# A change to a kernel

A Trainium2 kernel in raw Bass. Each change is traced through the code before it is run; then its result is given, and at the end why.

## The inputs

From the reference program:

~~~python
D_MODEL = 1024
BATCH = 1
SEQ = 512
DEPTH = 1
HEAD_DIM = 64
N_HEADS_A = 8
N_KV_A = 2
N_HEADS_B = 8
N_KV_B = 2
WIDTH_A = N_HEADS_A * HEAD_DIM
WIDTH_B = N_HEADS_B * HEAD_DIM
MIX_WIDTH = WIDTH_A + WIDTH_B
Q_BLOCK = 128
WINDOW = 128
GRID_W = 64
ROPE_THETA = 10000.0
EPS = 1e-6
D_FF = ((8 * D_MODEL + 3 * 256 - 1) // (3 * 256)) * 256
IN_COLS = (N_HEADS_A + 2 * N_KV_A + N_HEADS_B + 2 * N_KV_B) * HEAD_DIM
SPLITS = tuple(int(s) for s in np.cumsum([WIDTH_A, N_KV_A * HEAD_DIM, N_KV_A * HEAD_DIM,
                                           WIDTH_B, N_KV_B * HEAD_DIM])[:])
PLE_DIM = 256
D_POOL = D_MODEL // 2
POOL_WINDOWS = (2, 4, 8, 16)
N_POOL_GROUPS = len(POOL_WINDOWS)
POOL_GROUP_DIM = D_POOL // N_POOL_GROUPS
SB_HEADS = 8
SB_HEAD_DIM = 64
D_SB = SB_HEADS * SB_HEAD_DIM
D_FF_2 = ((8 * D_MODEL // 3 + 255) // 256) * 256
D_IN = D_POOL + 3 * D_SB + 2 * D_MODEL
RMS_EPS = 1e-6
_drawn_inputs = setup_inputs
def setup_inputs(seed=0):
    out = dict(first_inputs(seed))
    for name, value in second_inputs(seed + 1).items():
        if name != "x":
            out[name + "_2"] = value
    return out
def setup_inputs(seed=0):
    import zlib
    import numpy as np
    out = dict(_drawn_inputs(seed))
    spreads = {}
    factors = {'sink_b': 8.0,
     'norm_mix_2': 7.882,
     'pool_scale_2': 8.0,
     'norm_ffn_2': 19.236,
     'norm_ple_2': 64.0,
     'norm_final_2': 7.431,
     'p_2': 3.765,
     'w_ple_gate_2': 5.641,
     'w_ple_proj_2': 3.772}
    for name, (base, spread) in spreads.items():
        noise = np.random.default_rng([zlib.crc32(name.encode()), seed]).standard_normal(out[name].shape)
        drawn = base * np.exp(spread * noise) if base else spread * noise
        out[name] = __import__('jax').numpy.asarray(drawn.astype(out[name].dtype))
    for name, factor in factors.items():
        out[name] = (out[name] * factor).astype(out[name].dtype)
    return out
~~~

## The kernel

This version passes the check below. Parts that the changes do not touch are left out, as marked.

~~~python
D = 1024
S = 512
P = 128
KD = D // P
FF = 2816
KF = FF // P
HD = 64
NH = 8
NB = S // P
EPS = 1e-6
SCALE = HD ** -0.5
POOL_WINDOWS = (2, 4, 8, 16)
PADW = 16
RAW = 2048
NEG = -3.0e38
DOWN_TILES = KF // 2
UNITS_IN1, UNITS_OUT1 = 6, 4
UNITS_FF, UNITS_DOWN = 2 * (KF // 2), 2 * KD
UNITS_IN2, UNITS_BRANCH, UNITS_OUT2 = 16, 2, 4
U_IN1 = 0
U_OUT1 = U_IN1 + UNITS_IN1
U_FF1 = U_OUT1 + UNITS_OUT1
U_DOWN1 = U_FF1 + UNITS_FF
U_IN2 = U_DOWN1 + UNITS_DOWN
U_BRA = U_IN2 + UNITS_IN2
U_BRB = U_BRA + UNITS_BRANCH
U_OUT2 = U_BRB + UNITS_BRANCH
U_FF2 = U_OUT2 + UNITS_OUT2
U_DOWN2 = U_FF2 + UNITS_FF
# ... lines 30 to 40 stand in the diff
GAIN_W = [KD] * 8 + [4] * 3
GAIN_AT = {n: sum(GAIN_W[:i]) for i, n in enumerate(GAINS)}
G_QN = sum(GAIN_W)
G_KN = G_QN + 1
G_QROT, G_KROT = G_QN + 2, G_QN + 3
G_SINK = G_QN + 4
G_COLS = G_SINK + NH
C_ID, C_ONE, C_TRI, C_NEG1, C_SMASK = (P * i for i in range(5))
C_INVC = 5 * P
C1_AT = C_INVC + 4 * PADW
C_HONE, C_MASK = C1_AT, C1_AT + 2 * P
C_COSA, C_SINA, C_COSB, C_SINB = (C1_AT + 4 * P + S * i for i in range(4))
C_COLS = C_SINB + S
SINK_AT = 3 * P
ORDER1 = [5, 4, 0, 10, 1, 2, 6, 3, 7, 8, 9, 11]
LATE1 = 9
LATE_BANKS = (7, 6, 7)
LATE_PARTS = {0: (9, 0, 8), 2: (10, 0, 4), 4: (10, 4, 8), 6: (11, 0, 4), 8: (11, 4, 8)}
LATE_ROPE, LATE_TR, LATE_V = {8: (2, 3, 3, 4), 9: (4, 5, 6, 6), 10: (7, 8, 8, 9)}, 23, 25
V1 = [5, 11]
SPREAD_AFTER = {4: 0, 5: 1, 6: 2, 7: 3}
NORMED = [4, 0, 1, 2, 3]
ROPED = [c for c in ORDER1 if c not in V1]
HEAD_ROWS = [HD * (r // HD) + HD // 4 * (r % HD // 32) + (r % 16 if r % 32 < 16 else HD // 2 + r % 16) for r in range(P)]
PARTNER = [(r + 16) % 32 for r in range(32)]
ORDER2 = [*range(8, 12), *range(4, 8), *range(12, 16), *range(0, 4), *range(16, 32)]
STEPS = [(0, 2 * c + n, b, 0, NB) for c in range(NH // 2) for b in range(NB) for n in range(2)] + [
    (1, 2 * c + n, b, max(b - 1, 0), min(b + 2, NB)) for c in range(NH // 2) for b in range(NB) for n in range(2)]
def build(nc, xT, x, pT, weights, gains, consts, out):
    import concourse.bass as bass
    from concourse import mybir
    from contextlib import ExitStack
    f32, f32r = mybir.dt.float32, mybir.dt.float32r
    ACT = mybir.ActivationFunctionType
    ALU = mybir.AluOpType
    AX = mybir.AxisListType
    ctx = ExitStack()
    with ctx:
        def sb(name, shape, dt=f32, stack=ctx):
            return stack.enter_context(nc.sbuf_tensor(name, shape, dt))
        def sem(name):
            return ctx.enter_context(nc.semaphore(name))
        sb("first_row", [P, 224])
        X = sb("X", [P, KD, S])
        with ExitStack() as landing:
            w_raw = [sb(f"w_raw{i}", [P, RAW], stack=landing) for i in range(SLOTS)]
# ... lines 87 to 100 left out
        ones = sb("ones", [P, P])
# ... lines 102 to 111 left out
        sqsum = sb("sqsum", [P, S])
# ... lines 113 to 175 left out
        ps = ctx.enter_context(nc.psum_tensor("ps", [P, 8, S], f32))
# ... lines 177 to 196 left out
        ysq_ready, hsum_done, hvar_ready, hguess_ready, hroot_ready, hwide_ready, hspread, v_ready = (
            sem(n) for n in ("ysq_ready", "hsum_done", "hvar_ready", "hguess_ready",
                             "hroot_ready", "hwide_ready", "hspread", "v_ready"))
        vtr_done, roped, keys_ready = sem("vtr_done"), sem("roped"), sem("keys_ready")
        masks_ready, s_done, nmax_ready, exp_done, pn_ready, tr_done, pt_ready, av_done, ot_ready = (
            sem(n) for n in ("masks_ready", "scores_done", "negmax_ready", "exp_done", "prob_normed", "transposed",
                             "pt_ready", "av_done", "ot_ready"))
        z_done, ln_done, sp_ready, sp_masked, cum_done, a_done, av2_done, ob_ready = (
            sem(n) for n in ("z_done", "ln_done", "sp_ready", "sp_masked", "cum_done", "a_done", "av2_done", "ob_ready"))
        c2_ready, sp_hi, sp_lo = sem("c2_ready"), sem("sp_hi"), sem("sp_lo")
        v2tr_done, v2_ready = sem("v2tr_done"), sem("v2_ready")
        pooled, pl_hi_ready, pl_lo_ready = sem("pooled"), sem("pl_hi_ready"), sem("pl_lo_ready")
        ya_ready, ya_hi, ya_lo, yb_hi, yb_lo = (sem(n) for n in ("ya_ready", "ya_hi", "ya_lo", "yb_hi", "yb_lo"))
        sink_ready = sem("sink_ready")
        sig_ready, merged, m_hi_ready, m_lo_ready = (sem(n) for n in ("sig_ready", "merged", "m_hi_ready", "m_lo_ready"))
        x_new = [sem(f"x_new{i}") for i in range(3)]
        silu_ready, prod_ready, prod_hi, prod_lo = (
            sem(n) for n in ("silu_ready", "prod_ready", "prod_hi_ready", "prod_lo_ready"))
        half_done, half_in, half_added = sem("half_done"), sem("half_in"), sem("half_added")
        x_scaled, last_scaled, turned = sem("x_scaled"), sem("last_scaled"), sem("turned")
        out_ready, out_act, out_stored = sem("out_ready"), sem("out_act"), sem("out_stored")
        class Count:
            def __init__(self, sem, base=0):
                self.sem, self.base = sem, base
            def __call__(self, n):
                return self.sem, self.base + n
        NORM_EVENTS = ("squares",
                       "summed",
                       "total",
                       "var",
                       "guess",
                       "root",
                       "factor",
                       "f32",
                       "hi",
                       "lo")
        norm_sems = {e: sem("norm_" + e) for e in NORM_EVENTS}
        norm_counts = dict.fromkeys(NORM_EVENTS, 0)
        class Norm:
            def __init__(self, n, kind, before):
                self.n, self.before = n, before
                self.r_bank, self.ss_bank = R_BANK, SS_BANK
                (self.squares, self.summed, self.total, self.var, self.guess, self.root, self.factor, self.f32,
                 self.hi, self.lo) = (Count(norm_sems[e], norm_counts[e]) for e in NORM_EVENTS)
                self.kind = kind
# ... lines 242 to 248 stand in the diff
                    norm_counts[e] += (0 if kind == "late" and e in ("squares", "summed") else n if e == "squares" else self.sums if e == "summed" else
                                       n_f32 if e == "f32" else
                                       (n if kind in ("split", "late", "wide") else 0) if e in ("hi", "lo") else
                                       0 if kind == "wide" and e in ("root", "factor") else 1)
        norms = []
        for n, kind in ((KD, "late"), (4, "split"), (4, "split"), (KD, "added"), (KD, "wide"), (KD, "added"),
                        (KD, "wide"), (KD, "wide"), (KD, "wide"), (KD, "final")):
            norms.append(Norm(n, kind, norms[-1] if norms else None))
        (n_mix_pre, n_group_a, n_group_b, n_mix_post, n_ffn_pre, n_ffn_post, n_mix2, n_ffn2, n_ple,
         n_final) = norms
        n_group_a.r_bank = n_group_a.ss_bank = n_mix_pre.r_bank = n_mix_pre.ss_bank = n_group_b.ss_bank = SIDE_BANK
        PHASES = [("in1", 12, "A", 3, 1), ("out1", KD, "A", 4, 1), ("plep", 4, "A", 4, 1), ("ff1", 2 * KF, "D", 4, 1),
                  ("down1", KD, "A", 2, 2), ("plel", 4, "A", 4, 1), ("in2", 32, "D", 4, 1),
                  ("bra", KD, "D", 4, 1), ("brb", KD, "D", 4, 1), ("out2", KD, "D", 4, 1),
                  ("ff2", 2 * KF, "D", 4, 1), ("down2", KD, "D", 2, 2), ("pleg", KD, "D", 4, 1)]
        PLEG_BANKS = (2, 3, 0, 1, 6, 7, 2, 3)
        GROUP, EVAC, BEFORE, BASE, BANK = {}, {}, {}, {}, {}
        counts, groups, users = {"A": 0, "D": 0}, 0, {}
        for phase, n, engines, banks, parts in PHASES:
            BASE[phase] = (groups, counts["A"], counts["D"])
            for j in range(n):
                e = engines[j % len(engines)]
                groups += parts
                counts[e] += 1
                GROUP[phase, j] = groups
                EVAC[phase, j] = (e, counts[e])
                bank = j + 2 if phase in ("ff1", "in2") and 4 <= j < 6 else j % banks
                if phase == "in1" and j >= LATE1:
                    bank = LATE_BANKS[j - LATE1]
                if phase == "in2" and j >= 14:
                    bank = j - 8 if j < 16 else 7 if j % 4 == 1 else 6
                if phase == "pleg":
                    bank = PLEG_BANKS[j]
                BANK[phase, j] = bank
                BEFORE[phase, j] = users.get(bank) if bank < 4 or phase == "in2" and j in (14, 15) else None
                users[bank] = (e, counts[e])
        USED = []
        for phase, n, engines, banks, parts in PHASES:
            if phase in ("plep", "plel"):
                continue
            per = {"bra": 4, "brb": 4}.get(phase, 2)
            if parts == 2:
                USED += [g for j in range(n) for g in (GROUP[phase, j] - 1, GROUP[phase, j])]
            else:
                USED += [GROUP[phase, j + per - 1] for j in range(0, n, per)]
# ... lines 294 to 327 left out
        def quarter(t, q):
            return t[:, q * RAW // 4:(q + 1) * RAW // 4]
        def tiles_of(u):
            if U_DOWN1 <= u < U_IN2 or U_DOWN2 <= u < U_PLEG:
                return DOWN_TILES
            return 16
        @block.sync
        def _(sp):
            def load(u):
                slot, width = u % SLOTS, tiles_of(u) * P
                if u >= SLOTS:
                    sp.wait_ge(group_done, USED[u - SLOTS])
                if u == U_OUT1 + 2:
                    sp.wait_ge(av_done, NH)
                sp.dma_start(w_raw[slot][:, 0:width], weights[u, :, 0:width]).then_inc(raw_landed[slot], 16)
            for i, (k0, k1) in enumerate(X_PARTS):
                sp.dma_start(X[:, k0:k1, :], xT[k0 * P:k1 * P, :].rearrange("(k p) s -> p k s", p=P)
                             ).then_inc(x_landed[i], 16)
                if i != 1:
                    q = max(i - 1, 0)
                    sp.dma_start(quarter(w_raw[0], q), quarter(weights[0], q)).then_inc(first_landed[q], 16)
            load(1)
            sp.dma_start(c1[:, :], consts[:, C1_AT:]).then_inc(c1_landed, 16)
            load(2)
            for b in range(NB):
                sp.dma_start(x_rows[:, b * D:(b + 1) * D], x[b * P:(b + 1) * P, :]).then_inc(rows_landed[b], 16)
            for u in range(3, U_OUT1 + SLOTS):
                load(u)
            sp.wait_ge(s_done, 32)
            sp.dma_start(wp_raw[:, :], weights[N_UNITS, :, :]).then_inc(wp_landed, 16)
            for u in range(U_OUT1 + SLOTS, N_UNITS):
                load(u)
                if u == U_IN2 + SLOTS - 1:
                    sp.dma_start(E2[:, 0, 0:3 * P], consts[:, C_TRI:C_TRI + 3 * P]).then_inc(c2_landed, 16)
                    sp.dma_start(inv_count[:, :], consts[:, C_INVC:C_INVC + 4 * PADW]).then_inc(c2_landed, 16)
                if u == U_IN2 + SLOTS:
                    sp.wait_ge(*n_mix2.total(1))
                    sp.dma_start(wq_raw[:, :], weights[N_UNITS + 1, :, 0:4 * P]).then_inc(wq_landed, 16)
            for n, (b, part) in enumerate(((0, 0), (0, 1), (2, 0), (2, 1))):
                sp.wait_ge(out_act, n + 1)
                sp.dma_start(*store(b, part)).then_inc(out_stored, 16)
                sp.wait_ge(out_ready, n + 1)
                sp.dma_start(*store(b + 1, part)).then_inc(out_stored, 16)
            sp.wait_ge(out_stored, 16 * 2 * NB)
        @block.gpsimd
# ... lines 373 to 378 stand in the diff
                nc.gpsimd.memset(sqsum[:, :], 0.0).then_inc(nm.summed.sem, 1)
                for j in range(nm.sums - 1):
                    pool.wait_ge(*nm.squares(j + 1))
                    pool.wait_ge(*nm.summed(j + 1))
                    nc.gpsimd.tensor_tensor(sqsum[:, :], sqsum[:, :], sq[:, j % 2, :], ALU.add
                                            ).then_inc(nm.summed.sem, 1)
            def zero_masked(t):
                for at in (0, 512, 896, 1024):
                    v = t[:, at:at + P]
                    last = nc.gpsimd.affine_select(out=v, in_=v, compare_op=ALU.is_gt, fill=0.0, base=0,
                                                   pattern=[[1, P]], channel_multiplier=-1)
                return last
            for nm in norms[1:7]:
                sum_squares(nm)
            for h in range(NH):
                pool.wait_ge(sp_ready, h + 1)
                zero_masked(E2[:, h % 2, :]).then_inc(sp_masked, 1)
            for nm in norms[7:]:
                sum_squares(nm)
        @block.tensor
        def _(pe):
            def mm(out, lhsT, rhs, start=True, stop=True, loose=False):
                return nc.tensor.matmul(out, lhsT, rhs, start=start, stop=stop, skip_group_check=loose)
            def three(bank, slot, t, hi, lo, start, stop):
                whi = (wp_hi if slot is None else w_hi[slot])[:, t * P:(t + 1) * P]
                wlo = (wp_lo if slot is None else w_lo[slot])[:, t * P:(t + 1) * P]
                mm(ps[:, bank, :], whi, hi, start, False)
                mm(ps[:, bank, :], whi, lo, False, False)
                return mm(ps[:, bank, :], wlo, hi, False, stop)
            def wait_bank(phase, j):
                if BEFORE[phase, j]:
                    e, n = BEFORE[phase, j]
                    pe.wait_ge(evac_act if e == "A" else evac_dve, n)
            def group(slot, t0, ks, bank, hi, lo, start=True, stop=True, ready=None, hooks={}):
                for n, k in enumerate(ks):
                    if n in hooks:
                        hooks[n]()
                    if ready is not None:
                        pe.wait_ge(ready[0], ready[1] + k + 1)
                    last = three(bank, slot, t0 + n, hi[:, k, :], lo[:, k, :], start and n == 0,
                                 stop and n == len(ks) - 1)
                last.then_inc(group_done, 1)
            def first_units(phase, u, units, ks, hi, lo, readies, before={}, per=2):
                for n, (k, ready) in enumerate(zip(ks, readies)):
                    if n in before:
                        before[n]()
                    pe.wait_ge(*ready)
                    for j in range(per * units):
                        if n == 0:
                            wait_bank(phase, j)
                        if phase == "in1":
                            pe.wait_ge(first_lo, n // 2 + 1)
                        elif n == 0 and j % per == 0:
                            pe.wait_ge(lo_ready, u + j // per)
                        tile = 2 * n + j if phase == "in1" else j % per * len(ks) + n
                        last = three(BANK[phase, j], (u + j // per) % SLOTS, tile, hi[:, k, :], lo[:, k, :],
                                     n == 0, n == len(ks) - 1)
                        if n == len(ks) - 1:
                            last.then_inc(group_done, 1)
            def parts_of(count):
                return [count(k + 1) for k in KS]
            def unit(phase, u, j0, nchunks, ks, hi, lo, after=None, hooks={}):
                pe.wait_ge(lo_ready, u)
                for c in range(nchunks):
                    wait_bank(phase, j0 + c)
                    group(u % SLOTS, c * len(ks), ks, BANK[phase, j0 + c], hi, lo, hooks=hooks.get(j0 + c, {}))
                    if after:
                        after(j0 + c)
            def total(nm):
                for src, ready, n in ((sqsum[:, :], nm.summed, nm.n), (sq[:, (nm.n - 1) % 2, :], nm.squares, nm.n)):
                    pe.wait_ge(*ready(n))
                    for b in range(NB):
                        last = mm(ps[:, nm.ss_bank, b * P:(b + 1) * P], src[:, b * P:(b + 1) * P], ones[:, :],
# ... lines 452 to 462 stand in the diff
            def spread(out, b):
                return nc.tensor.transpose(out, stat[:, 3, b:b + 1].to_broadcast([P, P]), ident[:, :])
            def spread_heads(n):
                pe.wait_ge(hwide_ready, n + 1)
                if n == 0:
                    pe.wait_ge(v_ready, 1)
                elif n < len(NORMED) - 1:
                    pe.wait_ge(roped, ROPED.index(NORMED[n - 1]) + 1)
                else:
                    pe.wait_ge(hvar_ready, len(NORMED))
                for b in range(NB):
                    last = nc.tensor.transpose(ps[:, spread_bank(n), b * P:(b + 1) * P],
                                               rt[:, 2 + n % 2, b * P:(b + 1) * P], ident[:, :])
                last.then_inc(hspread, 1)
            def factor(nm):
                pe.wait_ge(*nm.root(1))
                if nm.before is not None:
                    pe.wait_ge(*nm.before.factor_used)
                for b in range(NB):
                    last = spread(ps[:, nm.r_bank, b * P:(b + 1) * P], b)
                last.then_inc(nm.factor.sem, 1)
            KS = range(KD)
            def item(j):
                c = ORDER1[j]
                if c in V1:
                    if j == 0:
                        pe.wait_ge(c0_landed, 32)
                    pe.wait_ge(evac_act, EVAC["in1", j][1])
                    for b in range(NB):
                        last = nc.tensor.transpose(ps[:, vee_bank(j), b * P:(b + 1) * P],
                                                   y_of(j)[:, b * P:(b + 1) * P], ident[:, :])
                    last.then_inc(vtr_done, 1)
                    return
                if c in NORMED:
                    n = NORMED.index(c)
                    if n:
                        pe.wait_ge(hvar_ready, n)
                    else:
                        pe.wait_ge(c1_landed, 16)
                    pe.wait_ge(ysq_ready, n + 1)
                    at = C_HONE - C1_AT
                    for b in range(NB):
                        o = 8 * n + 2 * b
                        last = mm(ps[:, HSUM_BANK, o:o + 2], ysq[:, n % 2, b * P:(b + 1) * P], c1[:, at:at + P:HD],
                                  n == 0 and b == 0, True, loose=True)
                    last.then_inc(hsum_done, 1)
            def scores(t):
                if t >= 32:
                    return
                kind, h, b, k0, k1 = STEPS[2 * t]
# ... lines 513 to 517 left out
                if kind == 0 and b == 0:
                    pe.wait_ge(roped, roped_upto(ORDER1.index(c)))
                    pe.wait_ge(keys_ready, 1)
                if kind and b == 0:
                    pe.wait_ge(roped, max(roped_upto(ORDER1.index(6 + c)), roped_upto(ORDER1.index(10))))
# ... lines 523 to 525 left out
                q, k = (QA, KA) if kind == 0 else (QB, KB)
                w = (k1 - k0) * P
                at = SINK_AT - w if kind else 0
                if kind:
                    pe.wait_ge(sink_ready, 2 * (t - 16) + 2)
                if kind:
                    for n in range(2):
                        bank = ps[:, (2 * t + n) % 4, at:at + w].rearrange("p (j c) -> p j c", c=P)
                        if k1 - k0 == 3:
                            mm(bank[:, 0:3:2, :], ident_r[:, :], mask_r[:, :, :], True, False, loose=True)
                        elif b:
                            mm(bank[:, 0, :], ident_r[:, :], mask_r[:, 0, :], True, False, loose=True)
                        else:
                            mm(bank[:, 1, :], ident_r[:, :], mask_r[:, 1, :], True, False, loose=True)
                for n in range(2):
                    r = slice(HD * n, HD * n + HD)
                    last = mm(ps[:, (2 * t + n) % 4, at:at + w], q[r, c, b * P:(b + 1) * P],
                              k[r, (c // 2 + n) % 2, k0 * P:k1 * P], kind == 0, True, loose=True)
# ... lines 544 to 546 left out
            for _ in range(WARM):
                mm(ps[:, SIDE_BANK, 0:P], zeros, zeros)
# ... lines 549 to 560 left out
            def late_part(j, k0, k1):
                u = j // 2
                if k0 == 0:
                    if j == 9:
                        pe.wait_ge(*n_mix_pre.factor_used)
                    elif j == 10:
                        pe.wait_ge(lo_ready, u)
                        pe.wait_ge(roped, ROPED.index(NORMED[-1]) + 1)
                    else:
                        pe.wait_ge(evac_act, EVAC["in1", 9][1])
                for k in range(k0, k1):
                    last = three(BANK["in1", j], u % SLOTS, j % 2 * KD + k, h_hi[:, k, :], h_lo[:, k, :],
                                 k == 0, k == KD - 1)
                if k1 == KD:
                    last.then_inc(group_done, 1)
            pe.wait_ge(v_ready, 1)
            def weighted(c, n):
                if n == 0:
                    if c == NH - 1:
                        pe.wait_ge(pt_ready, 64)
                    elif c:
                        pe.wait_ge(ot_ready, c)
                    else:
                        pe.wait_ge(evac_act, EVAC["in1", 10][1])
                    pe.wait_ge(pt_ready, 8 * (c + 1))
                order = ([(kb, 0, NB) for kb in range(NB)] if 2 * c < NH else
                         [(1, 0, 3), (0, 0, 2), (2, 1, 4), (3, 2, 4)])
                kb, q0, q1 = order[n]
                for g in (2 * c, 2 * c + 1):
                    r, v, kv = HD * (g % 2), (VA if g < NH else VB), (g % NH) // 4
                    part = mm(ps[r:r + HD, out_bank(c), q0 * P:q1 * P], v[:, kb, kv * HD:(kv + 1) * HD],
                              PT_slots[g % 4][:, kb, q0 * P:q1 * P], n == 0, n == len(order) - 1, loose=True)
                if n == len(order) - 1:
                    part.then_inc(av_done, 1)
            pe.wait_ge(masks_ready, 2)
            for s, (kind, h, b, k0, k1) in enumerate(STEPS):
                if s and s % 2 == 0:
                    scores(s // 2 + 1)
                if s in LATE_PARTS:
                    late_part(*LATE_PARTS[s])
                if s == 0:
                    spread_heads(len(NORMED) - 1)
                if s == 1:
                    pe.wait_ge(roped, ROPED.index(NORMED[-2]) + 1)
                if s >= 10 and s % 2 == 0:
                    weighted((s - 10) // 8, (s - 10) % 8 // 2)
                if s == LATE_TR:
                    item(11)
                pe.wait_ge(pn_ready, s + 1)
                if s >= 2:
                    pe.wait_ge(pt_ready, s - 1)
                for kb in range(k0, k1):
# ... lines 613 to 626 stand in the diff
            def total_group_b():
                sum_part(n_group_b, 2)
                sum_part(n_group_b, 3)
            first_units("out1", U_OUT1, 2, KS, h_hi, h_lo,
                        [nm.lo(k + 1) for nm in (n_group_a, n_group_b) for k in range(4)],
                        {1: total_group_b, 2: lambda: factor(n_group_b)})
            for u in range(2, UNITS_OUT1):
                unit("out1", U_OUT1 + u, 2 * u, 2, KS, h_hi, h_lo)
            def ple_early(j0, j1):
                pe.wait_ge(p_lo_ready, 1)
                pe.wait_ge(wp_lo_ready, 1)
                for j in range(j0, j1):
                    wait_bank("plep", j)
                    group(None, 2 * j, range(2), BANK["plep", j], p_hi, p_lo)
            def ple_late(j):
                pe.wait_ge(wl_lo_ready, 1)
                wait_bank("plel", j)
                for k in range(2):
                    whi, wlo = (wl[:, j, part, k * P:(k + 1) * P] for part in range(2))
                    bank = ps[:, BANK["plel", j], :]
                    mm(bank, whi, p_hi[:, k, :], k == 0, False)
                    mm(bank, whi, p_lo[:, k, :], False, False)
                    last = mm(bank, wlo, p_hi[:, k, :], False, k == 1)
                last.then_inc(group_done, 1)
            def ffn(phase, down, u_ff, u_down, nm, mids0, wide):
                if wide:
                    first_units(phase, u_ff, 2, KS, h_hi, h_lo, parts_of(nm.lo), {KD - 1: lambda: wide_total(nm)})
                else:
                    first_units(phase, u_ff, 1, KS, h_hi, h_lo, parts_of(nm.lo))
                    unit(phase, u_ff + 1, 2, 2, KS, h_hi, h_lo, hooks={2: {3: lambda: wide_total(nm)}})
                for u in range(2, UNITS_FF):
                    unit(phase, u_ff + u, 2 * u, 2, KS, h_hi, h_lo)
                for j in range(KD):
                    wait_bank(down, j)
                    for part in range(2):
                        u = u_down + 2 * j + part
                        pe.wait_ge(lo_ready, u)
                        group(u % SLOTS, 0, range(part * DOWN_TILES, (part + 1) * DOWN_TILES), j % 2, mid_hi, mid_lo,
                              part == 0, part == 1, (prod_lo, mids0) if j == 0 else None)
            total(n_mix_post)
            ple_early(0, 2)
            factor(n_mix_post)
            ple_early(2, 4)
            ffn("ff1", "down1", U_FF1, U_DOWN1, n_ffn_pre, 0, True)
            ple_late(0)
            total(n_ffn_post)
# ... lines 673 to 688 left out
            def pool_map(i, bank):
# ... lines 690 to 692 left out
                mm(ps[:, bank, :], wq_hi[:, wt], pl_hi[:, i, :], True, False)
                mm(ps[:, bank, :], wq_hi[:, wt], pl_lo[:, i, :], False, False)
                mm(ps[:, bank, :], wq_lo[:, wt], pl_hi[:, i, :], False, True).then_inc(pool_done, 1)
            ZAT = [0, 512, 1024, 896]
            Z2 = [ps[:, 3 * n:3 * n + 3, :].rearrange("p b s -> p (b s)") for n in range(2)]
            def both_scores(i):
# ... lines 699 to 703 left out
                for kb in range(NB):
                    for n in range(2):
                        w, r = S - kb * P, slice(HD * n, HD * n + HD)
                        last = mm(Z2[n][:, ZAT[kb]:ZAT[kb] + w], K2[r, i, kb * P:(kb + 1) * P], Q2[r, i, kb * P:S],
                                  kb < 3, True, loose=True)
                last.then_inc(z_done, 1)
            def gate_chunk(j):
                if j < 18:
                    pe.wait_ge(evac_dve, EVAC["in2", j - 2][1])
                elif j % 4 == 1:
# ... lines 714 to 719 left out
            def cumulate(h):
                Z = Z2[h % 2]
                for ready, e in ((sp_hi, E2_hi[:, h % 2, :]), (sp_lo, E2_lo[:, h % 2, :])):
                    pe.wait_ge(ready, h + 1)
                    for kb in range(NB):
                        for later in range(kb, NB):
                            w = S - later * P
                            o = ZAT[kb] + (later - kb) * P
                            last = mm(Z[:, o:o + w], c2[:, 0:P] if later == kb else c2[:, P:2 * P],
                                      e[:, ZAT[later]:ZAT[later] + w], False, True, loose=True)
                for kb in range(NB):
                    last = mm(Z[:, ZAT[kb]:ZAT[kb] + P], c2[:, 3 * P:4 * P], c2[:, 2 * P:3 * P], False, True,
                              loose=True)
                last.then_inc(cum_done, 1)
            def both_outputs(i):
                pe.wait_ge(a_done, 2 * i + 2)
                pe.wait_ge(pool_out, i + 1)
                for kb in range(NB):
                    for n in range(2):
                        w, r, h = S - kb * P, slice(HD * n, HD * n + HD), 2 * i + n
                        last = mm(ps[r, 7, kb * P:S], V2[:, kb, h * HD:(h + 1) * HD],
                                  A2[:, n, ZAT[kb]:ZAT[kb] + w], kb == 0, kb == 3, loose=True)
# ... lines 742 to 768 left out
            sqsum_all = sqsum[:, :]
            def final_part(i, src):
                for b in (2 * i, 2 * i + 1):
                    last = mm(ps[:, SUM_BANKS[i], b * P:(b + 1) * P], src[:, b * P:(b + 1) * P], ones[:, :],
                              src is sqsum_all and b == 2 * i, True, loose=True)
# ... lines 774 to 783 left out
            for i in range(2):
                bank = ps[:, GATE_BANKS[i], half_of(i)]
                for k in KS:
                    t = slice((KD + k) * P, (KD + k + 1) * P)
                    mm(bank, w_hi[slot][:, t], h_hi[:, k, half_of(i)], k == 0, False)
                    mm(bank, w_hi[slot][:, t], h_lo[:, k, half_of(i)], False, False)
                    last = mm(bank, w_lo[slot][:, t], h_hi[:, k, half_of(i)], False, k == KD - 1)
# ... lines 791 to 795 left out
            pe.wait_ge(*n_final.summed(KD - 1))
            final_part(0, sqsum_all)
            final_part(1, sqsum_all)
            pe.wait_ge(*n_final.squares(KD - 1))
            final_part(0, sq[:, 0, :])
            final_part(1, sq[:, 0, :])
            pe.wait_ge(*n_final.squares(KD))
            final_part(0, square).then_inc(n_final.total.sem, 1)
            pe.wait_ge(*n_final.squares(KD + 1))
            final_part(1, square).then_inc(n_final.total.sem, 1)
# ... lines 806 to 819 left out
        def _(act):
# ... lines 821 to 831 left out
            def square(nm, j, src):
                if j >= len(nm.squared):
                    act.wait_ge(*nm.summed(j))
                af(nm.squared[j % len(nm.squared)], src, ACT.Square).then_inc(nm.squares.sem, 1)
# ... lines 836 to 857 left out
            act.dma_start(ones[:, :], consts[:, C_ONE:C_ONE + P]).then_inc(c0_landed, 16)
# ... lines 859 to 873 left out
            def finish(j):
                c = ORDER1[j]
                if c in V1:
                    act.wait_ge(vtr_done, V1.index(c) + 1)
# ... lines 878 to 880 left out
                elif c in NORMED:
                    act.wait_ge(hvar_ready, NORMED.index(c) + 1)
                    n = NORMED.index(c)
                    link(af(head_stat(1, n), head_stat(0, n), ACT.Ln))
                    af(head_stat(2, n), head_stat(1, n), ACT.Exp, scale=-0.5).then_inc(hguess_ready, 1)
            def widen(j):
                n = NORMED.index(ORDER1[j])
# ... lines 888 to 892 left out
            def swap_keys(j):
                c = ORDER1[j]
                if c in (4, 10):
                    k = KA if c == 4 else KB
                    act.wait_ge(roped, ROPED.index(c) + 1)
# ... lines 898 to 900 left out
            def row_squares(b):
# ... lines 902 to 904 left out
                if b == NB - 1:
                    row.then_inc(n_mix_pre.total.sem, 1)
            def evacuate(j):
# ... lines 908 to 911 left out
                if c in NORMED:
                    n = NORMED.index(c)
# ... lines 914 to 946 left out
            def copy_pt(s):
                kind, h, b, k0, k1 = STEPS[s]
# ... lines 949 to 961 left out
            for s, (kind, h, b, k0, k1) in enumerate(STEPS):
                w = (k1 - k0) * P + kind
# ... lines 964 to 966 left out
                at = SINK_AT + 1 - w if kind else 0
# ... lines 968 to 986 left out
                if s in SQUARES_A:
                    square_group(n_group_a, 0, SQUARES_A.index(s))
                if s == GUESS_A:
                    guess(n_group_a)
                if s in HIGH_A:
                    high_one(n_group_a, h_hi, HIGH_A.index(s), 0)
                if s + 2 in SQUARES_B:
                    square_group(n_group_b, 4, SQUARES_B.index(s + 2))
# ... lines 995 to 997 left out
            act.wait_ge(*n_group_a.lo(4))
            square_group(n_group_b, 4, 2)
            copy_out(7)
            square_group(n_group_b, 4, 3)
            guess(n_group_b)
            high(n_group_b, h_hi, 4)
# ... lines 1004 to 1028 left out
            def ffn(phase, u_ff, mids0, nm, wide):
                for i in range(KF // 2):
                    if i or not wide:
# ... lines 1032 to 1084 left out
            def pl_high(i):
                act.wait_ge(pooled, i + 1)
# ... lines 1087 to 1157 left out
            def turned_out(b, part):
                act.wait_ge(turned, TURNED.index((b, part)) + 1)
# ... lines 1160 to 1174 left out
            def half_square(i):
                act.wait_ge(half_added, i + 1)
                if i == 0:
                    act.wait_ge(*n_final.summed(KD - 1))
                af(sq[:, 1, half_of(i)], X[:, KD - 1, half_of(i)], ACT.Square).then_inc(n_final.squares.sem, 1)
# ... lines 1180 to 1198 left out
        def _(dve):
# ... lines 1200 to 1220 left out
            def refine(out, v, r0):
                link(stt(out, v, -0.5, r0, ALU.mult, ALU.mult))
                link(tt(out, out, r0, ALU.mult))
                return stt(out, out, 1.5, r0, ALU.add, ALU.mult)
            def variance(nm, width=D):
                dve.wait_ge(*nm.total(1))
                ts(stat[:, 0, :], ps[:, nm.ss_bank, 0:S:P], 1.0 / width, ALU.mult, EPS, ALU.add
                   ).then_inc(nm.var.sem, 1)
            def wide_factors(nm):
                dve.wait_ge(*nm.total(1))
                ts(hf[:, 0, :], ps[:, nm.ss_bank, :], -0.5 / D, ALU.mult, -0.5 * EPS, ALU.add).then_inc(nm.var.sem, 1)
# ... lines 1232 to 1234 left out
                stt(factors_sb[:, :], hf[:, 0, :], 1.5, hf[:, 1, :], ALU.add, ALU.mult).then_inc(nm.f32.sem, 1)
# ... lines 1236 to 1239 left out
            def apply_scale(nm, src, name, k):
# ... lines 1241 to 1244 left out
                stt(hf[:, k % 2, :], src[:, k, :], gcol(name, k), ps[:, nm.r_bank, :], ALU.mult, ALU.mult
# ... lines 1246 to 1249 left out
            def apply(nm, src, name, dst_hi, dst_lo, n0=0):
                for k in range(nm.n + 1):
                    if k < nm.n:
                        apply_scale(nm, src, name, k)
# ... lines 1254 to 1263 left out
            def apply_post(nm, f, name, added, late, late_name, u_split):
                dve.wait_ge(*nm.factor(1))
                for k in range(KD + 1):
# ... lines 1267 to 1274 left out
                    if k < KD:
                        dve.wait_ge(*nm.f32(k + 1))
                        tt(X[:, k, :], X[:, k, :], step, ALU.add).then_inc(x_new[0], 1)
# ... lines 1278 to 1295 left out
            def finish_normed(j):
                c = ORDER1[j]
                dve.wait_ge(hspread, NORMED.index(c) + 1)
                dst, scale = (KA[:, 0, :], 1.0) if c == 4 else (QA[:, c, :], SCALE)
                stt(dst, y_of(j), scale, ps[:, spread_bank(NORMED.index(c)), :], ALU.mult, ALU.mult).then_inc(roped, 1)
# ... lines 1301 to 1306 left out
            def first_factors():
                dve.wait_ge(*n_mix_pre.total(1))
                ts(stat[:, 0, :], stat[:, 4, :], 1.0 / D, ALU.mult, EPS, ALU.add).then_inc(n_mix_pre.var.sem, 1)
# ... lines 1310 to 1313 left out
            def rope(j, ahead=False):
# ... lines 1315 to 1322 left out
                before = ORDER1[j - 1] if ORDER1[j - 1] in NORMED else None
                if before is None and j > 1:
                    dve.wait_ge(roped, ROPED.index(c))
# ... lines 1326 to 1329 left out
                if normed:
                    n = NORMED.index(c)
                    dve.wait_ge(hsum_done, n + 1)
                    stt(head_stat(0, n), ps[:, HSUM_BANK, 8 * n:8 * n + 8], 1.0 / HD, eps_columns, ALU.mult, ALU.add
# ... lines 1334 to 1336 left out
                if before is not None:
                    finish_normed(j - 1)
                out = y_of(j)
                if not normed:
                    dst = KB[:, 0, :] if key else QB[:, c - 6, :]
                    tt(dst, straight, crossed, ALU.add).then_inc(roped, 1)
                    return
                link(tt(out, straight, crossed, ALU.add))
                dve.wait_ge(hguess_ready, n + 1)
                refine(head_stat(3, n), head_stat(0, n), head_stat(2, n)).then_inc(hroot_ready, 1)
            def late_rope(j, part):
                i_roped = ROPED.index(ORDER1[j])
# ... lines 1349 to 1352 left out
                elif part == 1:
                    stt(straight, y_of(j), SCALE, c1[:, C_COSB - C1_AT:C_COSB - C1_AT + S], ALU.mult, ALU.mult)
                elif part == 2:
# ... lines 1356 to 1358 left out
                else:
                    dve.wait_ge(dve_self, late_marks[j])
                    tt(QB[:, ORDER1[j] - 6, :], straight, crossed, ALU.add).then_inc(roped, 1)
# ... lines 1362 to 1376 left out
            def negmax(s):
                if s >= 64:
                    return
                kind, h, b, k0, k1 = STEPS[s]
                dve.wait_ge(s_done, s // 2 + 1)
                at, end = (SINK_AT - (k1 - k0) * P, SINK_AT + 1) if kind else (0, S)
# ... lines 1383 to 1386 left out
            for s, (kind, h, b, k0, k1) in enumerate(STEPS):
# ... lines 1388 to 1401 left out
                if s == VAR_A:
                    variance(n_group_a, 4 * P)
                if s == ROOT_A:
                    factors(n_group_a)
                if s in SCALE_A:
                    apply_scale(n_group_a, OT[:, 0:4, :], "group_norm_a", SCALE_A.index(s))
                if s in LOW_A:
                    apply_low(n_group_a, h_hi, h_lo, LOW_A.index(s), 0)
            split(UNITS_IN1)
            split(UNITS_IN1 + 1)
            variance(n_group_b, 4 * P)
            factors(n_group_b)
            apply(n_group_b, OT[:, 4:8, :], "group_norm_b", h_hi, h_lo, 4)
# ... lines 1415 to 1425 left out
            def ffn(phase, u_ff, mids0, nm, wide):
                wide_factors(nm)
                for i in range(KF // 2):
                    if i or not wide:
# ... lines 1430 to 1471 left out
            def pool_group(g):
                w, u = POOL_WINDOWS[g], UP[:, g, :]
                src, step, n = u, 1, 0
                if g:
                    dve.wait_ge(pooled, g)
                while step < w:
                    dst = hf[:, n % 2, :]
                    nc.vector.tensor_copy(dst[:, 0:step], src[:, 0:step])
                    link(tt(dst[:, step:S], src[:, step:S], src[:, 0:S - step], ALU.add))
                    src, step, n = dst, 2 * step, n + 1
                tmp = hf[:, n % 2, 0:PADW]
                link(tt(tmp, src[:, 0:PADW], inv_count[:, g * PADW:(g + 1) * PADW], ALU.mult))
                tt(u[:, 0:PADW], tmp, u[:, 0:PADW], ALU.subtract)
                stt(u[:, PADW:S], src[:, PADW:S], 1.0 / w, u[:, PADW:S], ALU.mult, ALU.subtract
                    ).then_inc(pooled, 1)
# ... lines 1487 to 1490 left out
            def softplus(h):
                dve.wait_ge(ln_done, h + 1)
                e = E2[:, h % 2, :]
                stt(e, Z2[h % 2], 0.0, e, ALU.max, ALU.add).then_inc(sp_ready, 1)
# ... lines 1495 to 1524 left out
            for j in range(KD):
# ... lines 1526 to 1529 left out
                tt(GB[:, j, :], GB[:, j, :], GA[:, j, :], ALU.add).then_inc(merged, 1)
# ... lines 1531 to 1534 left out
            for j in range(KD):
                dve.wait_ge(group_done, GROUP["out2", j])
                tt(X[:, j, :], X[:, j, :], ps[:, j % 4, :], ALU.add).then_inc(evac_dve, 1)
# ... lines 1538 to 1543 left out
            for j in range(KD):
# ... lines 1545 to 1547 left out
                tt(X[:, j, :], X[:, j, :], ps[:, j % 2, :], ALU.add).then_inc(evac_dve, 1)
# ... lines 1549 to 1557 left out
            def gate_out(j):
                dve.wait_ge(gate_ready, j + 1)
                link(tt(hf[:, j % 2, :], hf[:, j % 2, :], PP[:, j, :], ALU.mult))
                tt(X[:, j, :], X[:, j, :], hf[:, j % 2, :], ALU.add).then_inc(x_new[1], 1)
# ... lines 1562 to 1574 left out
            def half_gate_out(i):
# ... lines 1576 to 1578 left out
                tt(X[:, KD - 1, h], X[:, KD - 1, h], hf[:, 1, h], ALU.add).then_inc(half_added, 1)
            def half_variance(i):
                b = slice(2 * i, 2 * i + 2)
                dve.wait_ge(*n_final.total(i + 1))
                ts(stat[:, 0, b], ps[:, SUM_BANKS[i], 2 * i * P:2 * i * P + 2 * P:P], 1.0 / D, ALU.mult, EPS, ALU.add).then_inc(n_final.var.sem, 1)
# ... lines 1584 to 1591 left out
            def turned_out(b, part):
                dve.wait_ge(turned, TURNED.index((b, part)) + 1)
# ... lines 1594 to 1601 left out
            dve.wait_ge(*n_final.squares(KD))
            tt(sq[:, 1, half_of(1)], X[:, KD - 1, half_of(1)], X[:, KD - 1, half_of(1)], ALU.mult
               ).then_inc(n_final.squares.sem, 1)
# ... lines 1605 to 1653 left out
def kernel(**inputs):
# ... lines 1655 to 1692 left out
    args = [nc.dram_tensor(n, v.shape, mybir.dt.from_np(v.dtype), kind="ExternalInput").ap()
            for n, v in arrays.items()]
    args.append(nc.dram_tensor("out", (S, D), mybir.dt.float32, kind="ExternalOutput").ap())
# ... lines 1696 to 1698 left out
~~~

## The check

Each version is built for the chip and then run in the instruction-level simulator with its race detector on. The run must end, and the outputs must be finite and agree with the reference within bounds. A version can fail by a data race, a semaphore race, a deadlock, NaN or inf, wrong values, a read of memory that it has not written, or a refusal by the build. The simulator fills memory that was never written with NaN and refuses most reads of bytes that still belong to an earlier tile.

## Change 1, to the kernel above

~~~diff
--- before.py
+++ after.py
@@ -30,11 +30,11 @@
 U_PLEG = U_DOWN2 + UNITS_DOWN
 N_UNITS = U_PLEG + 4
 SLOTS = 3
-SQUARES_A, SUMS_A = (18, 26, 34, 42), (33, 35, 37, 44)
+SQUARES_A, SUM_A = (18, 26, 34, 42), 45
 VAR_A, GUESS_A, ROOT_A, SPREAD_A = 46, 47, 48, 49
 SCALE_A, HIGH_A, LOW_A = (50, 53, 56, 59), (51, 54, 57, 60), (52, 55, 58, 61)
 WARM = 14
-SQUARES_B = (60, 62)
+SQUARES_B, SUM_B = (60, 62), 63
 LN_EXP, SILU, SIGMOID = "natural_log_exp_and_others", "silu_and_others", "sigmoid_and_others"
 GAINS = ["norm_mix_pre", "norm_mix_post", "norm_ffn_pre", "norm_ffn_post", "norm_mix_2", "norm_ffn_2",
          "norm_ple_2", "norm_final_2", "group_norm_a", "group_norm_b", "pool_scale_2"]
@@ -242,7 +242,8 @@
                 tiles = [sq[:, 0, :], sq[:, 1, :], hf[:, 0, :], hf[:, 1, :]]
                 self.squared = (tiles[2:] + tiles[:2] if kind == "split" and before.kind != "split" else tiles
                                 if kind == "split" else tiles[:2])
-                self.sums = n - 1 if kind == "split" else n - (kind == "final") + (kind == "wide")
+                self.pooled = (4 if before.kind != "split" else 2) if kind == "split" else 0
+                self.sums = self.pooled - 1 + n - self.pooled if kind == "split" else n - (kind == "final") + (kind == "wide")
                 n_f32 = {"split": n, "late": 1, "wide": 1, "added": n, "final": 0}[kind]
                 self.factor_used = self.f32(n_f32)
                 for e in NORM_EVENTS:
@@ -373,6 +374,14 @@
         def _(pool):
             def sum_squares(nm):
                 if nm.kind == "split":
+                    pool.wait_ge(*nm.before.total(1))
+                    pool.wait_ge(*nm.squares(1))
+                    for j in range(1, nm.pooled):
+                        pool.wait_ge(*nm.squares(j + 1))
+                        if j > 1:
+                            pool.wait_ge(*nm.summed(j - 1))
+                        nc.gpsimd.tensor_tensor(sqsum[:, :], nm.squared[0] if j == 1 else sqsum[:, :], nm.squared[j],
+                                                ALU.add).then_inc(nm.summed.sem, 1)
                     return
                 if nm.before is not None:
                     pool.wait_ge(*nm.before.total(1))
@@ -452,11 +461,18 @@
                                   ready is nm.summed and b == 0, True, loose=True)
                 last.then_inc(nm.total.sem, 1)
             def sum_part(nm, j):
-                pe.wait_ge(*nm.squares(j + 1))
+                if j < nm.pooled:
+                    pe.wait_ge(*nm.summed(nm.pooled - 1))
+                else:
+                    pe.wait_ge(*nm.squares(j + 1))
+                src = sqsum[:, :] if j < nm.pooled else nm.squared[j]
                 for b in range(NB):
-                    last = mm(ps[:, nm.ss_bank, b * P:(b + 1) * P], nm.squared[j][:, b * P:(b + 1) * P], ones[:, :],
-                              j == 0 and b == 0, True, loose=True)
-                last.then_inc((nm.total if j == nm.n - 1 else nm.summed).sem, 1)
+                    last = mm(ps[:, nm.ss_bank, b * P:(b + 1) * P], src[:, b * P:(b + 1) * P], ones[:, :],
+                              j < nm.pooled and b == 0, True, loose=True)
+                if j == nm.n - 1:
+                    last.then_inc(nm.total.sem, 1)
+                elif j >= nm.pooled:
+                    last.then_inc(nm.summed.sem, 1)
             def wide_total(nm):
                 pe.wait_ge(*nm.summed(nm.sums))
                 mm(ps[:, nm.ss_bank, :], ones[:, :], sqsum[:, :]).then_inc(nm.total.sem, 1)
@@ -613,14 +629,13 @@
                     last = nc.tensor.transpose(ps[:, tr_bank(s), (kb - k0) * P:(kb - k0 + 1) * P],
                                                prob[:, s % 3, (kb - k0) * P:(kb - k0 + 1) * P], ident[:, :])
                 last.then_inc(tr_done, 1)
-                if s in SUMS_A:
-                    sum_part(n_group_a, SUMS_A.index(s))
+                if s == SUM_A:
+                    sum_part(n_group_a, 3)
                 if s == SPREAD_A:
                     factor(n_group_a)
-                if s in SQUARES_B:
-                    if s == SQUARES_B[0]:
-                        pe.wait_ge(*n_group_a.factor_used)
-                    sum_part(n_group_b, SQUARES_B.index(s))
+                if s == SUM_B:
+                    pe.wait_ge(*n_group_a.factor_used)
+                    sum_part(n_group_b, 1)
             weighted(6, 3)
             for n in range(4):
                 weighted(7, n)
~~~

### Trace

1. The diff, hunk by hunk.
   - Constants: `SUMS_A` with four steps becomes `SUM_A = 45`, and `SUM_B = 63` is new.
   - `Norm`: `self.pooled` is 4 for group a and 2 for group b; `self.sums` for split norms gets a new expression, and it feeds `norm_counts["summed"]`.
   - Pool: split norms now add their squares into `sqsum` and increment `norm_summed`, after waits on `nm.before.total(1)` and `squares`.
   - PE `sum_part`: reads `sqsum` for `j < nm.pooled`, otherwise `nm.squared[j]`, into `ss_bank` (SIDE_BANK); the increments become conditional.
   - PE step loop: one `sum_part(n_group_a, 3)` at s = 45 and one `sum_part(n_group_b, 1)` at s = 63, behind `n_group_a.factor_used`.

2. Group a, tiles and pool adds. Its predecessor is the "late" norm, so `pooled` = 4 and `squared` = sq0, sq1, hf0, hf1. Pool waits for `n_mix_pre.total(1)`, then squares 1 and 2, and writes sq0 + sq1 to `sqsum` (summed 1). For j = 2 it waits for squares 3 and summed 1, and adds hf0 (summed 2). For j = 3 it waits for squares 4 and summed 2, and adds hf1 (summed 3). Is any `sqsum` byte read before it is written? The j = 1 add reads two square tiles rather than `sqsum`, so no memset is needed. All operands are [P, S] fp32 in SBUF, legal for this engine.

3. Group a on PE. At s = 45, `sum_part(n_group_a, 3)` has j = 3 < 4, so it waits for summed(3), value 3. The four matmuls cover columns 0 to 511, and start is true only at b = 0. On the PSUM page of the Trainium skill the first flagged matmul clears the bits of the whole bank for the quadrants it writes; the later three then overwrite disjoint columns. The last increments total. Could s = 45 close a cycle? ACT issues the fourth square at s = 42 and DVE needs the total at VAR_A = 46, so the place lies between producer and consumer. The summed increments for group a are three, all from Pool.

4. Could the reuse of square tiles race with Pool's reads? DVE's `apply_scale` writes hf only after the factor, which follows total, which PE issues after waiting for summed(3). Pool's reads of hf are finished by then. Group b's third and fourth squares go to sq0 and sq1 after ACT waits for `n_group_a.lo(4)`, later again. For hf0 and hf1 as group b's first two tiles, the body of `square_group` is left out; the new Pool reads of group a are covered by the same total in any case, given that scaling of group a lies before.

5. Group b, Pool. `pooled` = 2 and `squared` = hf0, hf1, sq0, sq1. Pool waits for `n_group_a.total(1)`, which means PE has read `sqsum`, so overwriting it is ordered. After squares 1 and 2 the single trip j = 1 writes hf0 + hf1 to `sqsum` and increments summed from 3 to 4. The loop `range(1, 2)` then ends.

6. Group b, PE. Its base for summed is 3, from group a's `sums` = 4 - 1 + 4 - 4 = 3, which agrees with step 2. At s = 63, `sum_part(n_group_b, 1)` waits for summed(1) = 4, met. It multiplies `sqsum` with start at b = 0. Here `j == nm.n - 1` is false and `j >= nm.pooled` is 1 >= 2, false, so nothing is incremented. In `total_group_b`, j = 2 waits for squares(3), reads sq0, accumulates without start, and takes `elif j >= nm.pooled`: summed goes to 5. Then j = 3 waits for squares(4), reads sq1, and takes the first branch: total is incremented and summed is not. The bank holds the right sum, because the columns were set at s = 63 and the later matmuls add.

7. Does the bookkeeping agree with 5? The new expression for group b is `self.pooled - 1 + n - self.pooled` = 2 - 1 + 4 - 2 = 3, so `norm_counts["summed"]` goes from 3 to 6. The real increments for group b are 1 from Pool and 1 from PE, two in all. In the former code PE gave three (j = 0, 1, 2), matching `n - 1`. In the new code the j = 0 and j = 1 parts leave one increment between them, so the expression is one too high. Group a escapes because its three adds give three.

8. Is there another increment that supplies the missing one? The former calls of `sum_part` were four, two and two, all printed, and they balanced the former count. The left-out lines are unchanged, so any increment there would have unbalanced the former count as well. The semaphore stands at 5 when group b is complete, and `n_mix_post` has base 6.

9. `n_mix_post`, kind "added", n = 8, on Pool. `sum_squares` passes `n_group_b.total(1)` and the memset of `sqsum` increments summed from 5 to 6. In the first trip, j = 0, Pool waits for `nm.squares(1)`, then for `nm.summed(1)`, which is 6 + 1 = 7. The only thing that would raise the semaphore is Pool's own `tensor_tensor` behind that wait. PE's `total(n_mix_post)` waits for summed(8) = 14 and adds nothing. ACT's third square waits for summed(2) = 8. DVE waits for the total in its variance work. No engine can move the count, so Pool stays at 7 with the semaphore at 6.

10. Is an earlier failure of another kind visible? The summed semaphore is incremented by two engines, Pool and PE. Pool's value 4 precedes PE's wait and later increment 5, and Pool's memset increment waits for group b's total, issued after 5. The increments are ordered, so no wait can be met by a mixed order. Squares counts are unchanged at four per group. The replaced waits on squares 1 to 4 in `sum_part` are carried through Pool's own waits and summed. The bank's former order with the group a factor stays, since `factor_used` is still awaited before s = 63 writes SIDE_BANK.

11. Weighing. The Pool accumulation, operands and bank use close in both groups. The count for group b does not: two increments against three booked. It puts the next norm's first self-wait one beyond anything that can arrive, on every schedule. The forecast is a hang at the first Pool add of `n_mix_post`, with the other engines stopped behind it.

Verdict before the run: it deadlocks (chance of passing: 3 in 100).

### Result

The version deadlocked.

~~~text
DeadlockException: Deadlock detected!
simulate(): machine quiescent with 55 timeline(s) still parked — deadlock:
  core 0 I-1729: parked on SemWait { wait: SyncWait { sync_type: semaphore, id: 123, ant_name: Some("evac_act"), wait_mode: sem_ge_imm, wait_value: Some(15), wait_reg: None }, receive_overhead_ns: 29 }
  core 0 I-1746: parked on Device
~~~

## Trying a fix

Steps 7 to 9 found it: group b books three `summed` increments and makes two. Only two of 55 parked lines are printed; `evac_act` 15 is out1 chunk 2, likely PE's `wait_bank` for chunk 6, behind ACT's third square. The booking must count only real increments.

~~~diff
--- before.py
+++ after.py
@@ -244,5 +244,5 @@
                                 if kind == "split" else tiles[:2])
                 self.pooled = (4 if before.kind != "split" else 2) if kind == "split" else 0
-                self.sums = self.pooled - 1 + n - self.pooled if kind == "split" else n - (kind == "final") + (kind == "wide")
+                self.sums = self.pooled - 1 + max(n - 1 - self.pooled, 0) if kind == "split" else n - (kind == "final") + (kind == "wide")
                 n_f32 = {"split": n, "late": 1, "wide": 1, "added": n, "final": 0}[kind]
                 self.factor_used = self.f32(n_f32)
~~~

Group a still books 3 + 0, and group b now books 1 + 1, so `n_mix_post` gets base 5. Pool's memset brings 6, which meets its first self-wait, and every later base moves down with it. PE's increment to 5 is ordered before the memset by group b's total. The remaining risk is a left-out wait on a group's summed count, or a fault after `n_mix_post` that the hang hid. Chance of passing: 90 in 100.

The patched version passed the check.

The run bears out that the booked count now equals the real one, and the check found no further fault behind the hang; the patched version was not run on a chip. The patch cures the fault. It gives up no part of the change. The link from `evac_act` 15 to PE's `wait_bank` and ACT's third square rests partly on left-out lines and stays likely, since the pass does not test it.

## Why change 1 failed

The rule comes from the code: a norm's base on a shared semaphore is the sum of earlier bookings, so each of those earlier bookings must equal the increments issued. Before the change, PE's first three parts of each group matched `n - 1`, with the last part signalling `total`. A wait above the reachable count cannot be satisfied on a chip either; the Trainium skill's page on debugging hangs lists unsatisfiable semaphore waits as a cause.

The trace in hindsight. The forecast was right. Step 7 decided it, and step 9 carried it to the hang; both recount correctly. Steps 2, 4, 5 and 6 have the square tiles the wrong way round. The printed `self.squared` gives `tiles[2:] + tiles[:2]` where the predecessor is not split, so group a uses hf0, hf1, sq0, sq1, and group b uses sq0, sq1, hf0, hf1. Step 4 is also wrong that the scaling of group a lies before group b's first two squares: ACT places these at s = 58 and 60, and the last entry of `SCALE_A` is 59. They go to sq0 and sq1, which that scaling does not write. The counts do not depend on either point, so the verdict stands. The trace did not predict which parked wait would be printed. Step 4 leaned on the left-out body of `square_group`, and step 8 inferred that no left-out line adds an increment. The patched version changes only the count, which supports step 8. It keeps the Pool adds and PE reads that steps 2 to 6 follow, which supports that scheme, though not the tile names given there, in the simulator only.

To carry over. When partial sums move between engines and semaphore bases are computed from a formula, count the increments each group really makes, allowing for a last part that signals another semaphore instead, and compare with the formula before reading the next group's first wait.
